# A change to a kernel

A Trainium2 kernel in raw Bass. Each change is traced through the code before it is run; then its result is given, and at the end why.

## The inputs

From the reference program:

~~~python
D_MODEL = 1024
BATCH = 1
SEQ = 512
DEPTH = 1
PLE_DIM = 256
SSD_WIDTH = D_MODEL // 2
ATT_WIDTH = D_MODEL - SSD_WIDTH
MIX_WIDTH = SSD_WIDTH + ATT_WIDTH
SSD_HEAD_DIM = 64
SSD_HEADS = SSD_WIDTH // SSD_HEAD_DIM
SSD_GROUPS = 2
SSD_STATE = 128
SSD_CONV = 4
SSD_CHUNK = 128
SSD_CONV_CH = SSD_WIDTH + 2 * SSD_GROUPS * SSD_STATE
SSD_NORM_EPS = 1e-5
ATT_HEAD_DIM = 64
ATT_HEADS = ATT_WIDTH // (2 * ATT_HEAD_DIM)
Q_BLOCK = 128
SUBLN_EPS = 1e-5
OFF_Z = 0
OFF_XBC = OFF_Z + SSD_WIDTH
OFF_DT = OFF_XBC + SSD_CONV_CH
OFF_Q = OFF_DT + SSD_HEADS
OFF_K = OFF_Q + ATT_WIDTH
OFF_V = OFF_K + ATT_WIDTH
IN_PROJ = OFF_V + ATT_WIDTH
N_EXPERTS = 32
TOP_K = 4
D_EXPERT = D_MODEL
SWIGLU_LIMIT = 7.0
SWIGLU_ALPHA = 1.702
EXPERT_BLOCK = 128
NORM_EPS = 1e-6
kernel_name = 'hybrid_ssd_diffattn_moe_ple'
~~~

The reference program's inputs, by name, type and shape:

~~~text
x: float32 [1, 512, 1024]
p: float32 [1, 1, 512, 256]
g_mix: float32 [1, 1024]
w_in: float32 [1, 1024, 3080]
conv_w: float32 [1, 4, 1024]
conv_b: float32 [1, 1024]
dt_bias: float32 [1, 8]
a_log: float32 [1, 8]
d_skip: float32 [1, 8]
ssd_norm_w: float32 [1, 512]
lam_q1: float32 [1, 64]
lam_k1: float32 [1, 64]
lam_q2: float32 [1, 64]
lam_k2: float32 [1, 64]
subln_w: float32 [1, 128]
w_out: float32 [1, 1024, 1024]
g_ffn: float32 [1, 1024]
w_router: float32 [1, 1024, 32]
b_router: float32 [1, 32]
w_up: float32 [1, 32, 1024, 2048]
b_up: float32 [1, 32, 2048]
w_down: float32 [1, 32, 1024, 1024]
b_down: float32 [1, 32, 1024]
g_ple: float32 [1, 1024]
w_ple_gate: float32 [1, 1024, 1024]
w_ple_proj: float32 [1, 256, 1024]
g_final: float32 [1024]
~~~

## The kernel

This version passes the check below. Parts that the changes do not touch are left out, as marked.

~~~python
import math
from contextlib import ExitStack
import concourse.bass as bass
from concourse import mybir
F32 = mybir.dt.float32
F32R = mybir.dt.float32r
I32 = mybir.dt.int32
U32 = mybir.dt.uint32
ALU = mybir.AluOpType
ACT = mybir.ActivationFunctionType
AX = mybir.AxisListType.X
P = 128
BANK = 512
# ... lines 14 to 21 left out
N_PARAMS = 8
# ... lines 23 to 25 left out
def hybrid_ssd_diffattn_moe_ple_kernel(
    nc, x, p, g_mix, w_in, conv_w, conv_b, dt_bias, a_log, d_skip, ssd_norm_w,
    lam_q1, lam_k1, lam_q2, lam_k2, subln_w, w_out, g_ffn, w_router, b_router,
    w_up, b_up, w_down, b_down, g_ple, w_ple_gate, w_ple_proj, g_final, out,
):
    T, D = x.shape[1], x.shape[2]
    NT = T // P
    KD = D // P
    PLE = p.shape[3]
    SSD_W = ssd_norm_w.shape[1]
    NH = dt_bias.shape[1]
    HP = SSD_W // NH
    NG = 2
    HG = NH // NG
# ... lines 40 to 42 left out
    CT = CH // P
    XT = SSD_W // P
    ATT_W = D - SSD_W
    AH = 4
    DH = lam_q1.shape[1]
    VH = 2 * DH
    E = w_router.shape[2]
    TOPK = 4
    OFF_Z, OFF_XBC = 0, SSD_W
    OFF_DT = OFF_XBC + CH
    OFF_Q = OFF_DT + NH
    OFF_K = OFF_Q + ATT_W
    OFF_V = OFF_K + ATT_W
    B = P
    EXTRA = T * TOPK // B
# ... lines 58 to 61 left out
    UP_CHUNKS, DOWN_CHUNKS = KD, KD // 2
# ... lines 63 to 65 left out
    SPLITS = UP_SPLIT + DOWN_SPLIT
    PARTS = 3
    assert len(SPLITS) % PARTS == 0 and len(DOWN_SPLIT) == PARTS
# ... lines 69 to 74 stand in the diff
    hn_rows = nc.dram_tensor("hn_rows", (T, D), F32).ap()
    y_rows = nc.dram_tensor("y_rows", (T * TOPK, D), F32).ap()
    x_v = x.rearrange("b (j p) d -> p (b j) d", p=P)
# ... lines 78 to 80 left out
    w_in_v = w_in.rearrange("o (k p) n -> p (o k) n", p=P)
# ... lines 82 to 85 left out
    with ctx:
        place = {}
        def sb(name, shape, dt=F32):
            place[name] = -(-nc.sbuf_base // 32) * 32
            return ctx.enter_context(nc.sbuf_tensor(name, shape, dt))
        def sem(name):
            return ctx.enter_context(nc.semaphore(name))
        ring = sb("ring", [P, SLOTS, SLOT])
        xres = sb("xres", [P, NT, D])
        hT = sb("hT", [P, KD, T])
        xbcT = sb("xbcT", [P, CT, T])
        qkT = sb("qkT", [P, 2 * AH, T])
        zs = sb("zs", [P, NT, SSD_W])
        vt = sb("vt", [P, NT, ATT_W])
        work = sb("work", [P, 4608])
        ident = sb("ident", [P, P])
        upper = sb("upper", [P, P])
        strict = sb("strict", [P, P])
        ones = sb("ones", [P, P])
        attmask = sb("attmask", [P, P])
# ... lines 106 to 112 stand in the diff
        alog = sb("alog", [P, NH])
        dskip = sb("dskip", [P, NH])
        normw = sb("normw", [P, SSD_W])
# ... lines 116 to 121 stand in the diff
        ssq = sb("ssq", [P, 20])
        rstd = sb("rstd", [P, 20])
        dts = sb("dts", [P, 12, NT * NH])
# ... lines 125 to 137 left out
        def over(name, host, at, cols):
            return nc.alloc_sbuf_tensor_at(name, [P, cols], F32R, offset=place[host] + 4 * at)
        w_hi = [over(f"w_hi{b}", "ring", (RING + 2 * b) * SLOT, SLOT) for b in range(PARTS)]
# ... lines 141 to 146 stand in the diff
        bias_tab = over("bias_tab", "hT", 0, 3 * D)
        up_hot = sb("up_hot", [2 * E, B], F32R)
        down_hot = sb("down_hot", [2 * E, B], F32R)
        def carve(buf, at, shape):
            n = 1
            for s in shape:
                n *= s
            v = buf[:, at:at + n]
            if len(shape) == 2:
                v = v.rearrange("p (a b) -> p a b", a=shape[0])
            if len(shape) == 3:
# ... lines 158 to 163 stand in the diff
        b_tok = carve(work, 3 * SSD_W, [NG * NS])
        cb_mask = carve(work, 3 * SSD_W + 256, [NG, P])
        seg = carve(work, 4 * SSD_W, [NH, P])
        prevT = carve(work, 6 * SSD_W, [SSD_W])
        yrow = carve(work, 7 * SSD_W, [SSD_W])
        ysq = carve(work, 8 * SSD_W, [SSD_W])
        probs = carve(work, 0, [2, 2, T])
        wgt = carve(work, 4 * T, [2, T])
        wgtT = carve(work, 6 * T, [2, T])
        logits = carve(work, 2048, [NT, E])
        top8 = carve(work, 2176, [NT, 8])
        topi_u = carve(work, 2208, [NT * 8]).bitcast(U32).rearrange("p (a b) -> p a b", a=NT)
        topi = carve(work, 2240, [NT, 8])
        chosen = carve(work, 2272, [NT, E])
        rankv = carve(work, 2400, [NT, E])
        onehot = carve(work, 2528, [NT, E])
        small = carve(work, 2656, [64])
        counts = carve(work, 2720, [E])
        extra = carve(work, 2752, [E])
        cum = carve(work, 2784, [E])
        blk_e = carve(work, 2816, [EXTRA])
        blk_b = carve(work, 2848, [EXTRA])
        sel = carve(work, 2880, [EXTRA, E])
        sel2 = carve(work, 2880 + EXTRA * E, [EXTRA, E])
# ... lines 188 to 190 left out
        gate_s, up_s, sig_s = [carve(qk_flat, q * D, [D]) for q in range(3)]
        bias_rows = qk_flat[:, D:4 * D]
        x_whole = carve(vt_flat, 0, [len(UP_WHOLE), B])
        a_whole = carve(vt_flat, 2 * B, [2 * len(DOWN_WHOLE), B])
        gfin = vt_flat[:, D:2 * D]
        wrt = carve(zs_flat, 0, [KD, E])
        gffn = zs_flat[:, KD * E:KD * E + D]
        xg = zs_flat[:, 0:D]
        yg = zs_flat[:, D:2 * D]
        slot_hot = carve(work, 0, [NT, B])
        hT_flat = hT[:, :, :].rearrange("p a b -> p (a b)")
        xbc_flat = xbcT[:, :, :].rearrange("p a b -> p (a b)")
        p_rows = carve(vt_flat, 0, [NT, PLE])
        pT = carve(hT_flat, 3 * D, [2, T])
        w_proj_s = carve(work, 2 * D, [2, D])
        pw = carve(hT_flat, 0, [NT, D])
        gple = vt_flat[:, 0:D]
        sig_t = carve(qk_flat, D, [2, D])
        squares = carve(qk_flat, 0, [D])
        lam_prod = carve(work, 4 * D, [2, DH])
        lamv = carve(work, 4 * D + 2 * DH, [4, DH])
        iota_i = work[:, 4 * D + 6 * DH:4 * D + 6 * DH + P].bitcast(I32)
        osq = xbcT[:, 0, :]
        orow = xbcT[:, NT:2 * NT, :]
        out_row = carve(zs_flat, 0, [2, D])
        def dense(slot):
            return ring[:, slot, :].rearrange("p (k n) -> p k n", k=KD)
        ps = ctx.enter_context(nc.psum_tensor("ps", [P, 8, BANK], F32))
        x_loaded = [sem(f"x_loaded{j}") for j in range(NT)]
        gain_loaded = sem("gain_loaded")
        params_loaded = sem("params_loaded")
# ... lines 222 to 226 left out
        slot_loaded = [sem(f"slot_loaded{s}") for s in range(SLOTS)]
        up_loaded = [sem(f"up_loaded{k}") for k in range(UP_CHUNKS)]
        down_loaded = [sem(f"down_loaded{c}") for c in range(DOWN_CHUNKS)]
        consts_ready = sem("consts_ready")
        squared = sem("squared")
# ... lines 232 to 237 stand in the diff
        bias_ready = sem("bias_ready")
        projected = sem("projected")
# ... lines 240 to 336 left out
        N_PROJ_CH = CT
        G_Z = CT
# ... lines 339 to 344 stand in the diff
            if k in UP_WHOLE:
                eng.wait_ge(up_used, i * UP_CHUNKS + k + 1)
# ... lines 347 to 357 left out
        def _(sp):
            for j in range(NT):
                sp.dma_start(xres[:, j, :], x_v[:, j, :]).then_inc(x_loaded[j], 16)
            sp.wait_ge(gain_loaded, 16)
# ... lines 362 to 372 stand in the diff
                             ).then_inc(up_loaded[k], 16)
            def load_down(e, c):
                rows = slice(c * 2 * P, (c + 1) * 2 * P)
                src = (w_down[0, e, rows, :] if isinstance(e, int)
# ... lines 377 to 388 stand in the diff
            sp.dma_start(gffn, g_ffn.to_broadcast([P, D])).then_inc(gffn_loaded, 16)
            sp.wait_ge(attended, UNITS)
            for q in range(2):
                rows = slice(q * E, (q + 1) * E)
                sp.dma_start(bias_rows[rows, 0:2 * D], b_up[0]).then_inc(bias_rows_loaded, 16)
                sp.dma_start(bias_rows[rows, 2 * D:3 * D], b_down[0]).then_inc(bias_rows_loaded, 16)
            sp.dma_start(p_rows, p.rearrange("o b (j p) c -> p (o b j) c", p=P)).then_inc(p_loaded, 16)
            sp.dma_start(gfin, g_final.rearrange("(a n) -> a n", a=1).to_broadcast([P, D])).then_inc(tail_loaded, 16)
            for j in range(NT):
                sp.wait_ge(normed, NT + j + 1)
                sp.dma_start(hn_v[:, j, :], hrow[:, j % 2, :]).then_inc(hn_stored[j], 16)
            def load_block(i, e, before):
                for k in range(UP_CHUNKS):
                    if k >= RING:
                        wait_up_free(sp, i, k - RING)
                    elif k + RING < UP_CHUNKS:
                        wait_up_free(sp, i - 1, k + RING)
                    elif is_static(i, 2):
# ... lines 407 to 429 left out
            for c in range(4):
# ... lines 431 to 434 left out
                sp.dma_start(ring[:, c, :].rearrange("p (f n) -> p f n", f=2),
                             w_gate_v[:, 2 * c:2 * c + 2, :]).then_inc(slot_loaded[c], 16)
            sp.wait_ge(down_used, (n - 1) * DOWN_CHUNKS + 1)
            sp.dma_start(gple, g_ple.to_broadcast([P, D])).then_inc(gple_loaded, 16)
            sp.wait_ge(scattered, n * 16)
            for j in range(NT):
# ... lines 441 to 443 left out
                sp.dma_start(ring[:, s:s + 2, :].rearrange("p a n -> p (a n)"), y_v[j]).then_inc(y_loaded[j % Y_BUFS], 16)
# ... lines 445 to 450 left out
        def _(pool):
# ... lines 452 to 476 left out
            pool.reg_mov(last_token, T - 1)
            last_row = pool.alloc_register("last_row")
            pool.reg_mov(last_row, T * TOPK - 1)
# ... lines 480 to 511 left out
        def _(act):
# ... lines 513 to 515 left out
                steps += 1
                ins.then_inc(act_step, 1)
                act.wait_ge(act_step, steps)
# ... lines 519 to 525 stand in the diff
                    act.dma_start(convw_t[:, k, :], conv_w[0, k].rearrange("(t p) -> p t", p=P)).then_inc(params_loaded, 16)
                act.dma_start(dtb[:], row(dt_bias)).then_inc(params_loaded, 16)
                act.dma_start(alog[:], row(a_log)).then_inc(params_loaded, 16)
            def load_late_params():
                with nc.allow_non_contiguous_dma(reason="small parameters by partition"):
                    for dst, src in ((dskip[:], d_skip), (normw[:], ssd_norm_w),
                                     (lamv[:, 0, :], lam_q1), (lamv[:, 1, :], lam_k1), (lamv[:, 2, :], lam_q2),
                                     (lamv[:, 3, :], lam_k2), (subln[:], subln_w), (brt[:], b_router)):
                        act.dma_start(dst, row(src)).then_inc(late_params_loaded, 16)
            def square_of_tile(col, j):
                if col >= 1:
                    act.wait_ge(squared, col)
                nc.scalar.activation(squares, xres[:, j, :], ACT.Square,
                                     accum_out=ssq[:, col:col + 1]).then_inc(squared, 1)
# ... lines 540 to 555 stand in the diff
            nc.scalar.activation(dts[:, 4, :], dts[:, 3, :], ACT.Ln).then_inc(dt_l, 1)
            act.wait_ge(lam_dots, 1)
            nc.scalar.activation(lam_s[:, 2:4], lam_s[:, 0:2], ACT.Exp).then_inc(lam_exps, 1)
            def copy_group(g):
                act.wait_ge(projected, g + 1)
                bank = ps[:, g % 2, :]
                if g < G_QK:
                    ins = nc.scalar.activation(zs[:, g - G_Z, :], bank, ACT.Silu)
                elif g < G_QK + AH:
                    ins = nc.scalar.activation(qkT[:, g - G_QK, :], bank, ACT.Copy, scale=float(DH) ** -0.5)
                elif g < G_V:
                    ins = nc.scalar.activation(qkT[:, g - G_QK, :], bank, ACT.Copy)
                else:
                    ins = nc.scalar.activation(vt[:, g - G_V, :], bank, ACT.Copy)
# ... lines 570 to 575 stand in the diff
            for c in range(NT):
                act.wait_ge(seg_ready, c + 1)
                nc.scalar.activation(seg, seg, ACT.Exp).then_inc(seg_exp, 1)
# ... lines 579 to 584 stand in the diff
                    act.wait_ge(y_root, c)
                for q in range(NG):
                    ins = nc.scalar.activation(ysq[:, q * half:(q + 1) * half], yrow[:, q * half:(q + 1) * half],
                                               ACT.Square, accum_out=ssq[:, 16 + q:17 + q])
                    ins.then_inc(y_squared, 1)
                act.wait_ge(y_mean, c + 1)
# ... lines 591 to 596 stand in the diff
                                     ACT.Copy).then_inc(mix_copied, 1)
            def exp_unit(u):
                nk = (u // AH + 1) * P
# ... lines 600 to 607 left out
            def copy_w(u):
# ... lines 609 to 612 left out
                nc.scalar.activation(wgtT[:, u % 2, 0:nk], ps[:, 4 + u % 2, 0:nk], ACT.Copy).then_inc(w_copied, 1)
# ... lines 614 to 620 left out
            def copy_o(b):
                act.wait_ge(mix_turned, NT + b + 1)
                nc.scalar.activation(hT[:, XT:KD, b * P:(b + 1) * P], ps[:, 6 + b % 2, :].rearrange("p (k t) -> p k t", k=AH),
                                     ACT.Copy).then_inc(mix_copied, 1)
# ... lines 625 to 640 left out
            def split_hi(i, q, after_loop=False):
# ... lines 642 to 648 left out
                elif is_static(i, 1):
# ... lines 650 to 655 left out
                if is_up:
                    act.wait_ge(up_loaded[chunk], 16 * (i + 1))
                    nc.scalar.activation(w_hi[b][:], ring[:, chunk % RING, :], ACT.Copy).then_inc(up_hi, 1)
                else:
                    act.wait_ge(down_loaded[chunk], 16 * i)
                    nc.scalar.activation(w_hi[b][:], ring[:, 2 + chunk, :], ACT.Copy).then_inc(down_hi, 1)
# ... lines 662 to 664 left out
            def copy_y(i):
# ... lines 666 to 668 left out
                nc.scalar.activation(yg.rearrange("p (a n) -> p a n", a=2), ps[:, 4:6, :], ACT.Copy).then_inc(y_ready, 1)
            turned = ps[:, 6:8, :].rearrange("p a (k n) -> p (a k) n", n=B)
            def copy_x(i):
                act.wait_ge(x_turned, i + 1)
                nc.scalar.activation(x_whole, turned[:, UP_WHOLE[0]:KD:UP_WHOLE[1] - UP_WHOLE[0], :], ACT.Copy).then_inc(xT_hi_ready, 1)
                nc.scalar.activation(xT_hi, turned, ACT.Copy).then_inc(xT_hi_ready, 1)
            def copy_a(i):
                act.wait_ge(a_turned, i + 1)
                nc.scalar.activation(a_whole, turned[:, 0:2 * len(DOWN_WHOLE), :], ACT.Copy).then_inc(aT_hi_ready, 1)
                nc.scalar.activation(aT_hi, turned, ACT.Copy).then_inc(aT_hi_ready, 1)
# ... lines 679 to 694 left out
            nc.scalar.activation(bias_tab[0:2 * E, :], bias_rows[0:2 * E, :], ACT.Copy).then_inc(bias_hi, 1)
# ... lines 696 to 707 left out
            copy_a(n_blocks - 1)
            for q in range(len(UP_SPLIT), len(SPLITS)):
# ... lines 710 to 716 stand in the diff
                b = 2 * (j % 2)
                nc.scalar.activation(pw[:, j, :].rearrange("p (a n) -> p a n", a=2), ps[:, b:b + 2, :], ACT.Copy).then_inc(pw_copied, 1)
# ... lines 719 to 730 left out
            def copy_gate_input(j):
                act.wait_ge(norm_turned, 2 * NT + j + 1)
                b = 4 + 2 * (j % 2)
                nc.scalar.activation(gT[j % 2][0], ps[:, b:b + 2, :].rearrange("p a (k t) -> p (a k) t", k=4),
                                     ACT.Copy).then_inc(gT_hi_ready, 1)
# ... lines 736 to 762 left out
        def _(pe):
            mm = nc.tensor.matmul
            def turn_rows(stage, j):
                s = stage * NT + j
                pe.wait_ge(normed, s + 1)
                if s % NT >= 2:
                    pe.wait_ge(norm_copied, s - 1)
                for k in range(KD):
                    last = nc.tensor.transpose(ps[:, 4 + 2 * (j % 2) + k // 4, (k % 4) * P:(k % 4 + 1) * P],
                                               hrow[:, j % 2, k * P:(k + 1) * P], ident[:])
                last.then_inc(norm_turned, 1)
# ... lines 774 to 776 left out
            def project(g):
                if g >= 2:
                    if g - 2 < G_Z:
                        pe.wait_ge(conv_done, g - 1)
# ... lines 781 to 815 stand in the diff
            mm(ps[:, 3, 0:NT * NH], upper[:], adt, start=True, stop=True)
            mm(ps[:, 3, NT * NH:2 * NT * NH], ones[:], adt, start=True, stop=True).then_inc(cum_ready, 1)
            def ssd_turn(c):
                tok = slice(c * P, (c + 1) * P)
# ... lines 820 to 826 left out
                for t in range(XT):
                    nc.tensor.transpose(ps[:, 2, t * P:(t + 1) * P], xbcT[:, t, tok], ident[:])
                for q in range(NG):
                    nc.tensor.transpose(ps[:, 3, q * P:(q + 1) * P], xbcT[:, XT + q, tok], ident[:])
                for q in range(NG):
                    mm(ps[:, 3, (NG + q) * P:(NG + q + 1) * P], xbcT[:, XT + q, tok], xbcT[:, XT + NG + q, tok],
                       start=True, stop=True)
                for h in range(NH):
                    last = mm(ps[:, 4 + h // HG, (h % HG) * P:(h % HG + 1) * P],
                              dts[:, 6, c * NH + h:c * NH + h + 1].to_broadcast([P, P]), upper[:], start=True, stop=True)
                last.then_inc(ssd_turned, 1)
            def ssd_sum(c):
                tok = slice(c * P, (c + 1) * P)
# ... lines 840 to 842 left out
                for h in range(NH):
                    mm(ps[:, 6, h * HP:(h + 1) * HP], seg[:, h, :], xdt[:, h * HP:(h + 1) * HP], start=True, stop=True)
                if c >= 1:
                    for q in range(NG):
                        mm(ps[:, 7, q * HG * HP:(q + 1) * HG * HP], xbcT[:, XT + NG + q, tok],
                           prevT[:, q * HG * HP:(q + 1) * HG * HP], start=True, stop=True)
                for q in range(NG):
                    last = mm(ps[:, 2, q * HG * HP:(q + 1) * HG * HP], b_tok[:, q * NS:(q + 1) * NS],
                              xdec[:, q * HG * HP:(q + 1) * HG * HP], start=True, stop=True)
                last.then_inc(ssd_summed, 1)
            g = G_QK
            for c in range(NT):
                ssd_turn(c)
                for _ in range(PER_CHUNK - 1):
                    project(g)
                    g += 1
                ssd_sum(c)
                project(g)
                g += 1
            for c in range(NT):
# ... lines 863 to 867 left out
                for t in range(XT):
                    last = nc.tensor.transpose(ps[:, 6 + c % 2, t * P:(t + 1) * P], zs[:, c, t * P:(t + 1) * P], ident[:])
                last.then_inc(mix_turned, 1)
            pe.wait_ge(proj_copied, N_GROUPS - G_Z)
            def score(u):
                b, h = u // AH, u % AH
                nk = (b + 1) * P
                for j in range(2):
                    if u >= 2:
                        pe.wait_ge(expd, 2 * (u - 2) + j + 1)
                    half = slice(j * DH, (j + 1) * DH)
                    mm(ps[:, (u % 2) * 2 + j, 0:nk], qkT[half, h, b * P:(b + 1) * P], qkT[half, AH + h, 0:nk],
                       start=True, stop=True).then_inc(scored, 1)
            def turn_w(u):
# ... lines 882 to 885 left out
                for k in range(b + 1):
                    last = nc.tensor.transpose(ps[:, 4 + u % 2, k * P:(k + 1) * P], wgt[:, u % 2, k * P:(k + 1) * P], ident[:])
                last.then_inc(w_turned, 1)
            def attend(u):
# ... lines 890 to 896 left out
                for k in range(b + 1):
                    last = mm(ps[:, 6 + b % 2, h * VH:(h + 1) * VH], wgtT[:, u % 2, k * P:(k + 1) * P],
                              vt[:, k, h * VH:(h + 1) * VH], start=(k == 0), stop=(k == b))
                last.then_inc(attended, 1)
            def turn_o(b):
# ... lines 902 to 904 left out
                for h in range(AH):
                    last = nc.tensor.transpose(ps[:, 6 + b % 2, h * P:(h + 1) * P], orow[:, b, h * VH:(h + 1) * VH], ident[:])
# ... lines 907 to 916 left out
            def project_mix(j, ks):
                for c in range(4):
                    w = dense(OUT_SLOT + c)
                    for k in ks:
                        last = mm(ps[:, 2 * (j % 2) + c // 2, (c % 2) * WCOL:(c % 2 + 1) * WCOL],
                                  hT[:, k, j * P:(j + 1) * P], w[:, k, :], start=(k == 0 and c % 2 == 0),
# ... lines 923 to 929 stand in the diff
            turn_o(1)
            for j in range(NT):
# ... lines 932 to 934 left out
                last = project_mix(j, range(XT if j == 0 else 0, KD))
# ... lines 936 to 942 left out
            pe.wait_ge(norm_copied, 2 * NT)
            pe.wait_ge(mixed_added, NT)
            pe.wait_ge(router_loaded, 16)
            for j in range(NT):
                for k in range(KD):
                    last = mm(ps[:, 0, j * E:(j + 1) * E], xbcT[:, k, j * P:(j + 1) * P], wrt[:, k, :],
                              start=(k == 0), stop=(k == KD - 1))
            last.then_inc(routed, 1)
            pe.wait_ge(p_loaded, 16)
            for j in range(NT):
                for k in range(2):
                    last = nc.tensor.transpose(ps[:, 2 + k, j * P:(j + 1) * P], p_rows[:, j, k * P:(k + 1) * P], ident[:])
            last.then_inc(p_turned, 1)
            pe.wait_ge(chosen_ready, 1)
            for j in range(NT):
                for i in range(j + 1):
                    mm(ps[:, 1, j * E:(j + 1) * E], (strict if i == j else ones)[:], chosen[:, i, :],
                       start=(i == 0), stop=(i == j))
            for i in range(NT):
                last = mm(ps[:, 1, NT * E:(NT + 1) * E], ones[:], chosen[:, i, :], start=(i == 0), stop=(i == NT - 1))
            last.then_inc(placed, 1)
            def sum_idx(i):
# ... lines 965 to 969 left out
                for j in range(NT):
                    last = mm(ps[:, 6, 0:1], slot_hot[:, j, :], val_tab[:, j, bass.ds(i, 1)], start=(j == 0), stop=(j == NT - 1))
                last.then_inc(idx_summed, 1)
            def turn_rows_of(rows, done):
                for k in range(KD):
                    last = nc.tensor.transpose(ps[:, 6 + k // 4, (k % 4) * B:(k % 4 + 1) * B], rows[:, k * P:(k + 1) * P], ident[:])
                last.then_inc(done, 1)
# ... lines 977 to 1058 left out
            def project_p(j):
                if j >= 2:
                    pe.wait_ge(pw_copied, j - 1)
                for h in range(2):
                    for k in range(2):
                        last = mm(ps[:, 2 * (j % 2) + h, :], pT[:, k, j * P:(j + 1) * P], w_proj_s[:, k, h * BANK:(h + 1) * BANK],
                                  start=(k == 0), stop=(k == 1))
                last.then_inc(pw_done, 1)
            def project_gate(j, chunks):
                if chunks[0] == 0:
                    pe.wait_ge(norm_copied, 2 * NT + j + 1)
# ... lines 1070 to 1073 left out
                hi, lo = gT[j % 2]
                for c in chunks:
                    if j == 0:
                        pe.wait_ge(gate_lo_ready, c + 1)
                    for f in range(2):
                        k = 2 * c + f
                        for part, (x_part, w_part) in enumerate(((hi, gate_hi[c]), (lo, gate_hi[c]), (hi, gate_lo[c]))):
                            for h in range(2):
                                last = mm(ps[:, 2 * (j % 2) + h, :], x_part[:, k, :], w_part[:, f * D + h * BANK:f * D + (h + 1) * BANK],
                                          start=(k == 0 and part == 0), stop=(k == KD - 1 and part == 2))
# ... lines 1084 to 1095 left out
        def _(dve):
# ... lines 1097 to 1103 left out
            def heads(table):
                return table.unsqueeze(2).to_broadcast([P, NH, HP])
            def by_head(a):
                return a.rearrange("p (h e) -> p h e", h=NH)
            def rms(col, n, eps):
                dve.wait_ge(squared, col + 1)
                v.tensor_scalar(ssq[:, col:col + 1], ssq[:, col:col + 1], 1.0 / n, eps, ALU.mult, ALU.add).then_inc(scaled, 1)
                dve.wait_ge(rooted, col + 1)
                link(v.reciprocal(rstd[:, col:col + 1], rstd[:, col:col + 1]))
            def norm_rows(stage, j, col=None):
                s = stage * NT + j
                col = s if col is None else col
                rms(col, D, NORM_EPS)
                if j >= 2:
# ... lines 1118 to 1147 stand in the diff
                link(v.tensor_scalar(xbcT[:, t, :], u, convw_t[:, CONV - 1, t:t + 1], convb_t[:, t:t + 1], ALU.mult, ALU.add))
                for k in range(CONV - 1):
                    back = CONV - 1 - k
                    ins = v.scalar_tensor_tensor(xbcT[:, t, back:T], u[:, 0:T - back], convw_t[:, k, t:t + 1],
                                                 xbcT[:, t, back:T], ALU.mult, ALU.add)
# ... lines 1153 to 1160 stand in the diff
                                 dtb[:].unsqueeze(1).to_broadcast([P, NT, NH]), ALU.add))
            link(v.tensor_scalar(d[2], d[0], -1.0, None, ALU.mult))
            v.tensor_tensor(d[1], d[0], d[2], ALU.min).then_inc(dt_pre, 1)
# ... lines 1164 to 1177 left out
            v.tensor_tensor(d[6].rearrange("p (j h) -> p j h", h=NH), d[0].rearrange("p (j h) -> p j h", h=NH),
                            alog[:].unsqueeze(1).to_broadcast([P, NT, NH]), ALU.mult).then_inc(adt_ready, 1)
# ... lines 1180 to 1188 left out
            link(v.tensor_tensor(lam_s[:, 0:1], lam_s[:, 2:3], lam_s[:, 3:4], ALU.subtract))
# ... lines 1190 to 1192 left out
            link(v.tensor_copy(dts[:, 8, :], ps[:, 3, 0:NHT]))
            link(v.tensor_copy(dts[:, 10, :], ps[:, 3, NHT:2 * NHT]))
# ... lines 1195 to 1200 stand in the diff
            for c in range(NT):
                dve.wait_ge(ssd_turned, c + 1)
                link(v.tensor_copy(xs_tok, ps[:, 2, :]))
                link(v.tensor_copy(b_tok, ps[:, 3, 0:NG * NS]))
                v.tensor_tensor(cb_mask, ps[:, 3, NG * NS:].rearrange("p (q l) -> p q l", q=NG),
                                upper[:].unsqueeze(1).to_broadcast([P, NG, P]), ALU.mult).then_inc(ssd_read, 1)
                dve.wait_ge(ssd_read, c + 1)
                for h in range(NH):
                    ins = v.tensor_scalar(seg[:, h, :], ps[:, 4 + h // HG, (h % HG) * P:(h % HG + 1) * P],
                                          dts[:, 11, c * NH + h:c * NH + h + 1], 0.0, ALU.add, ALU.min)
                    if h < NH - 1:
# ... lines 1212 to 1217 left out
                for q in range(NG):
                    ins = v.tensor_tensor(seg[:, q * HG:(q + 1) * HG, :], seg[:, q * HG:(q + 1) * HG, :],
                                          cb_mask[:, q:q + 1, :].to_broadcast([P, HG, P]), ALU.mult)
# ... lines 1221 to 1241 left out
                link(v.reciprocal(att_s[:, 0, 0:NG], rstd[:, 16:16 + NG]))
                for q in range(NG):
                    cols = slice(q * half, (q + 1) * half)
                    ins = v.scalar_tensor_tensor(zs[:, c, cols], yrow[:, cols], att_s[:, 0, q:q + 1], normw[:, cols],
                                                 ALU.mult, ALU.mult)
# ... lines 1247 to 1252 stand in the diff
                nk = (b + 1) * P
                for j in range(2):
# ... lines 1255 to 1259 left out
            def weigh(u):
# ... lines 1261 to 1268 left out
                v.scalar_tensor_tensor(wgt[:, u % 2, 0:nk], probs[:, u % 2, 0, 0:nk], a[:, 4:5], wgt[:, u % 2, 0:nk],
                                       ALU.mult, ALU.subtract).then_inc(weighed, 1)
# ... lines 1271 to 1273 left out
            def norm_o(b):
                for h in range(AH):
                    cols = slice(h * VH, (h + 1) * VH)
                    ins = v.scalar_tensor_tensor(orow[:, b, cols], orow[:, b, cols], o_inv[:, b * AH + h:b * AH + h + 1],
# ... lines 1278 to 1296 left out
            for j in range(NT):
                dve.wait_ge(mixed, j + 1)
                xj = xres[:, j, :].rearrange("p (a n) -> p a n", a=2)
# ... lines 1300 to 1307 stand in the diff
                for j in range(NT):
                    ins = v.tensor_scalar(slot_hot[:, j, :], iota[:, 0:B], pos_tab[:, j, bass.ds(i, 1)], None, ALU.is_equal)
# ... lines 1310 to 1320 left out
            def copy_x(i):
                dve.wait_ge(xT_hi_ready, 2 * (i + 1))
                v.tensor_tensor(xT_lo, turned, xT_hi, ALU.subtract).then_inc(xT_ready, 1)
            def copy_a(i):
                dve.wait_ge(aT_hi_ready, 2 * (i + 1))
                v.tensor_tensor(aT_lo, turned, aT_hi, ALU.subtract).then_inc(aT_ready, 1)
            def split_lo(i, q):
                chunk, b = SPLITS[q], q % PARTS
                if q < len(UP_SPLIT):
                    dve.wait_ge(up_hi, i * len(UP_SPLIT) + q + 1)
                    v.tensor_tensor(w_lo[b][:], ring[:, chunk % RING, :], w_hi[b][:], ALU.subtract).then_inc(up_lo, 1)
                else:
                    q -= len(UP_SPLIT)
                    dve.wait_ge(down_hi, (i - 1) * len(DOWN_SPLIT) + q + 1)
                    v.tensor_tensor(w_lo[b][:], ring[:, 2 + chunk, :], w_hi[b][:], ALU.subtract).then_inc(down_lo, 1)
            def mark_expert(i, dst, done):
                expert = float(i) if isinstance(i, int) else block_expert_f[0:2 * E, bass.ds(i, 1)]
                v.tensor_scalar(dst[:], expert_of[0:2 * E, :].to_broadcast([2 * E, B]), expert, None, ALU.is_equal).then_inc(done, 1)
# ... lines 1339 to 1346 left out
            def clamp(i):
                dve.wait_ge(up_used, UP_CHUNKS * (i + 1))
                four = [g_or_u.rearrange("p (a n) -> p a n", a=4) for g_or_u in (gate_s, up_s)]
                v.tensor_scalar(four[0], ps[:, 0:4, 0:BANK:2], SWIGLU_LIMIT, None, ALU.min).then_inc(gate_clamped, 1)
                v.tensor_scalar(four[1], ps[:, 0:4, 1:BANK:2], -SWIGLU_LIMIT, SWIGLU_LIMIT, ALU.max, ALU.min).then_inc(up_clamped, 1)
# ... lines 1352 to 1434 left out
            v.tensor_tensor(bias_tab[E:2 * E, :], bias_rows[E:2 * E, :], bias_tab[E:2 * E, :], ALU.subtract).then_inc(bias_ready, 1)
            split_lo(0, 0)
            dve.wait_ge(routed, 1)
            v.tensor_tensor(logits, ps[:, 0, 0:NT * E].rearrange("p (j e) -> p j e", e=E),
                            brt[:].unsqueeze(1).to_broadcast([P, NT, E]), ALU.add).then_inc(logits_read, 1)
# ... lines 1440 to 1444 left out
            v.tensor_tensor(gates[:], top8[:, :, 0:TOPK], top8[:, :, 0:1].to_broadcast([P, NT, TOPK]),
                            ALU.subtract).then_inc(top_shifted, 1)
            link(v.tensor_copy(topi, topi_u))
            for r in range(TOPK):
                dst = chosen if r == 0 else onehot
# ... lines 1450 to 1471 left out
            dve.wait_ge(norm_turned, 2 * NT)
# ... lines 1473 to 1494 left out
            def split_gate(c):
                dve.wait_ge(gate_hi_ready, c + 1)
                v.tensor_tensor(gate_lo[c][:], ring[:, c, :], gate_hi[c][:], ALU.subtract).then_inc(gate_lo_ready, 1)
# ... lines 1498 to 1511 left out
            def copy_gate_input(j):
                dve.wait_ge(gT_hi_ready, j + 1)
                b = 4 + 2 * (j % 2)
                v.tensor_tensor(gT[j % 2][1], ps[:, b:b + 2, :].rearrange("p a (k t) -> p (a k) t", k=4), gT[j % 2][0],
                                ALU.subtract).then_inc(norm_copied, 1)
            def add_ple(j):
                dve.wait_ge(gate_sig, j + 1)
                link(v.tensor_tensor(sig_t[:, j % 2, :], pw[:, j, :], sig_t[:, j % 2, :], ALU.mult))
                v.tensor_tensor(xres[:, j, :], xres[:, j, :], sig_t[:, j % 2, :], ALU.add).then_inc(ple_added, 1)
            def norm_x3(j):
# ... lines 1522 to 1525 left out
                v.scalar_tensor_tensor(out_row[:, j % 2, :], xres[:, j, :], rstd[:, s:s + 1], gfin, ALU.mult, ALU.mult).then_inc(out_ready, 1)
# ... lines 1527 to 1565 left out
~~~

## The check

Each version is built for the chip and then run in the instruction-level simulator with its race detector on. The run must end, and the outputs must be finite and agree with the reference within bounds. A version can fail by a data race, a semaphore race, a deadlock, NaN or inf, wrong values, a read of memory that it has not written, or a refusal by the build. The simulator fills memory that was never written with NaN and refuses most reads of bytes that still belong to an earlier tile.

## Change 1, to the kernel above

~~~diff
--- before.py
+++ after.py
@@ -69,6 +69,8 @@
     SLOT = 2048
     SLOTS = 12
     RING = 6
+    IN_CHUNKS, IN_RING = 12, 4
+    IN_PARTS = 3
     OUT_SLOT = 8
     Y_BUFS = 2
     WCOL = SLOT // KD
@@ -106,7 +108,6 @@
         iota = sb("iota", [P, P])
         token4_i = sb("token4_i", [P, NT], I32)
         token4 = sb("token4", [P, NT])
-        gmix_t = sb("gmix_t", [P, KD])
         convw_t = sb("convw_t", [P, CONV, CT])
         convb_t = sb("convb_t", [P, CT])
         dtb = sb("dtb", [P, NH])
@@ -116,6 +117,8 @@
         subln = sb("subln", [P, VH])
         brt = sb("brt", [P, E])
         wdt = sb("wdt", [P, KD, NH])
+        wdt_hi = sb("wdt_hi", [P, KD, NH], F32R)
+        wdt_lo = sb("wdt_lo", [P, KD, NH], F32R)
         expert_of = sb("expert_of", [P, 1])
         expert_tmp = sb("expert_tmp", [P, 1])
         expert_i = sb("expert_i", [P, 1], I32)
@@ -141,6 +144,10 @@
         w_lo = [over(f"w_lo{b}", "ring", (RING + 2 * b + 1) * SLOT, SLOT) for b in range(PARTS)]
         xT_hi, xT_lo, aT_hi, aT_lo = [over(name, "xbcT", q * D, D).ap().rearrange("p (k n) -> p k n", n=B)
                                       for q, name in enumerate(("xT_hi", "xT_lo", "aT_hi", "aT_lo"))]
+        in_hi = [over(f"in_hi{b}", "ring", (IN_RING + 2 * b) * SLOT, SLOT) for b in range(IN_PARTS)]
+        in_lo = [over(f"in_lo{b}", "ring", (IN_RING + 2 * b + 1) * SLOT, SLOT) for b in range(IN_PARTS)]
+        h_hi = over("h_hi", "hT", 0, KD * T).ap().rearrange("p (k t) -> p k t", k=KD)
+        h_lo = over("h_lo", "ring", (IN_RING + 2 * IN_PARTS) * SLOT, KD * T).ap().rearrange("p (k t) -> p k t", k=KD)
         gate_lo = [over(f"gate_lo{c}", "ring", c * SLOT, SLOT) for c in range(4)]
         gate_hi = [w_hi[1], w_lo[1], w_hi[2], w_lo[2]]
         gT = [(xT_hi, xT_lo), (aT_hi, aT_lo)]
@@ -158,6 +165,8 @@
                 v = v.rearrange("p (a b c) -> p a b c", a=shape[0], b=shape[1])
             return v
         hrow = carve(work, 0, [2, D])
+        gmix = carve(work, 2 * D, [D])
+        dt_rows = work[0:NH, 3 * D:3 * D + T]
         xs_tok = carve(work, 0, [SSD_W])
         xdt = carve(work, SSD_W, [SSD_W])
         xdec = carve(work, 2 * SSD_W, [SSD_W])
@@ -232,6 +241,13 @@
         scaled = sem("scaled")
         rooted = sem("rooted")
         normed = sem("normed")
+        h_hi_ready = sem("h_hi_ready")
+        in_hi_ready = sem("in_hi_ready")
+        in_lo_ready = sem("in_lo_ready")
+        wdt_hi_ready = sem("wdt_hi_ready")
+        wdt_lo_ready = sem("wdt_lo_ready")
+        dt_by_head = sem("dt_by_head")
+        dt_rows_ready = sem("dt_rows_ready")
         norm_turned = sem("norm_turned")
         norm_copied = sem("norm_copied")
         bias_hi = sem("bias_hi")
@@ -339,6 +355,8 @@
         G_QK = G_Z + NT
         G_V = G_QK + 2 * AH
         N_GROUPS = G_V + NT
+        Z_CHUNKS, V_CHUNKS = (4, 5), (10, 11)
+        G_IN = [2 * m + 2 for m in range(4)] + [G_QK] * 2 + [G_QK + 2 * m + 2 for m in range(4)] + [N_GROUPS] * 2
         PER_CHUNK = (N_GROUPS - G_QK) // NT
         UNITS = NT * AH
         def wait_up_free(eng, i, k):
@@ -362,11 +380,19 @@
             sp.wait_ge(params_loaded, 16 * N_PARAMS)
             def load_dense(slot, src, col):
                 sp.dma_start(dense(slot), src[:, :, col:col + WCOL]).then_inc(slot_loaded[slot], 16)
-            cols = ([OFF_XBC + WCOL * i for i in range(4)] + [OFF_Z + WCOL * i for i in range(2)]
-                    + [OFF_Q + WCOL * i for i in range(2)] + [OFF_K + WCOL * i for i in range(2)]
-                    + [OFF_V + WCOL * i for i in range(2)])
-            for s, col in enumerate(cols):
-                load_dense(s, w_in_v, col)
+            for m in range(IN_CHUNKS):
+                if m >= IN_RING:
+                    sp.wait_ge(in_lo_ready, m - IN_RING + 1)
+                slot = m % IN_RING
+                if m in Z_CHUNKS or m in V_CHUNKS:
+                    first, at = (Z_CHUNKS[0], OFF_Z) if m in Z_CHUNKS else (V_CHUNKS[0], OFF_V)
+                    ks = slice((m - first) * KD // 2, (m - first + 1) * KD // 2)
+                    sp.dma_start(ring[:, slot, :].rearrange("p (k n) -> p k n", n=BANK),
+                                 w_in_v[:, ks, at:at + BANK]).then_inc(slot_loaded[slot], 16)
+                elif m < Z_CHUNKS[0]:
+                    load_dense(slot, w_in_v, OFF_XBC + WCOL * m)
+                else:
+                    load_dense(slot, w_in_v, OFF_Q + WCOL * (m - Z_CHUNKS[1] - 1))
             def load_up(e, k):
                 sp.dma_start(ring[:, k % RING, :], w_up[0, e, k * P:(k + 1) * P, :] if isinstance(e, int)
                              else w_up[0, bass.ds(e, 1), k * P:(k + 1) * P, :].rearrange("a p n -> (a p) n")
@@ -377,12 +403,14 @@
                        else w_down[0, bass.ds(e, 1), rows, :].rearrange("a q n -> (a q) n"))
                 sp.dma_start(ring[:, 2 + c, :].rearrange("p (f n) -> p f n", f=2),
                              src.rearrange("(f p) n -> p f n", p=P)).then_inc(down_loaded[c], 16)
-            done = ([2 * i + 2 for i in range(4)] + [G_QK] * 2 + [G_QK + 2 * i + 2 for i in range(4)] + [N_GROUPS] * 2)
             for k in range(RING):
-                sp.wait_ge(projected, done[k])
+                if k < IN_RING:
+                    sp.wait_ge(in_lo_ready, IN_CHUNKS - IN_RING + k + 1)
+                else:
+                    sp.wait_ge(projected, G_IN[9])
                 load_up(0, k)
+            sp.wait_ge(projected, N_GROUPS)
             for c in range(4):
-                sp.wait_ge(projected, done[OUT_SLOT + c])
                 load_dense(OUT_SLOT + c, w_out_v, WCOL * c)
             sp.wait_ge(mix_turned, NT)
             sp.dma_start(wrt, w_router.rearrange("o (k p) e -> p (o k) e", p=P)).then_inc(router_loaded, 16)
@@ -519,7 +547,7 @@
             def row(v):
                 return v.to_broadcast([P, v.shape[1]])
             with nc.allow_non_contiguous_dma(reason="small parameters by partition"):
-                act.dma_start(gmix_t[:], g_mix.rearrange("o (k p) -> p (o k)", p=P)).then_inc(gain_loaded, 16)
+                act.dma_start(gmix, row(g_mix)).then_inc(gain_loaded, 16)
                 act.dma_start(wdt[:], w_in_v[:, :, OFF_DT:OFF_DT + NH]).then_inc(params_loaded, 16)
                 act.dma_start(convb_t[:], conv_b.rearrange("o (k p) -> p (o k)", p=P)).then_inc(params_loaded, 16)
                 for k in range(CONV):
@@ -540,16 +568,36 @@
             def root_of_tile(col):
                 act.wait_ge(scaled, col + 1)
                 nc.scalar.activation(rstd[:, col:col + 1], ssq[:, col:col + 1], ACT.Sqrt).then_inc(rooted, 1)
+            def copy_h(j):
+                act.wait_ge(norm_turned, j + 1)
+                b = 4 + 2 * (j % 2)
+                nc.scalar.activation(h_hi[:, :, j * P:(j + 1) * P], ps[:, b:b + 2, :].rearrange("p a (k t) -> p (a k) t", k=4),
+                                     ACT.Copy).then_inc(h_hi_ready, 1)
+            def split_in(m):
+                if m >= IN_PARTS:
+                    act.wait_ge(projected, G_IN[m - IN_PARTS])
+                act.wait_ge(slot_loaded[m % IN_RING], 16 * (m // IN_RING + 1))
+                nc.scalar.activation(in_hi[m % IN_PARTS][:], ring[:, m % IN_RING, :], ACT.Copy).then_inc(in_hi_ready, 1)
             for j in range(NT):
                 act.wait_ge(x_loaded[j], 16)
                 square_of_tile(j, j)
                 root_of_tile(j)
+                if 1 <= j < 3:
+                    copy_h(j - 1)
+            split_in(0)
+            copy_h(2)
+            copy_h(3)
+            split_in(1)
             load_late_params()
             act.wait_ge(params_loaded, 16 * N_PARAMS)
+            nc.scalar.activation(wdt_hi[:], wdt[:], ACT.Copy).then_inc(wdt_hi_ready, 1)
+            split_in(2)
             link(nc.scalar.activation(alog[:], alog[:], ACT.Exp))
             for t in range(CT):
                 act.wait_ge(conv_done, t + 1)
                 nc.scalar.activation(xbcT[:, t, :], xbcT[:, t, :], ACT.Silu).then_inc(conv_silu, 1)
+                if t % 2:
+                    split_in(IN_PARTS + t // 2)
             act.wait_ge(dt_pre, 1)
             nc.scalar.activation(dts[:, 2, :], dts[:, 1, :], ACT.Exp).then_inc(dt_e, 1)
             act.wait_ge(dt_u, 1)
@@ -570,6 +618,8 @@
                 ins.then_inc(proj_copied, 1)
             for g in range(G_Z, G_QK):
                 copy_group(g)
+            split_in(7)
+            split_in(8)
             act.wait_ge(cum_args, 1)
             nc.scalar.activation(dts[:, 8:11, :], dts[:, 8:11, :], ACT.Exp).then_inc(cum_exp, 1)
             g = G_QK
@@ -579,6 +629,8 @@
                 for _ in range(PER_CHUNK - 1):
                     copy_group(g)
                     g += 1
+                if c == 1:
+                    split_in(10)
                 act.wait_ge(y_gated, c + 1)
                 half = SSD_W // NG
                 if c >= 1:
@@ -591,6 +643,10 @@
                 nc.scalar.activation(rstd[:, 16:16 + NG], ssq[:, 16:16 + NG], ACT.Sqrt).then_inc(y_root, 1)
                 copy_group(g)
                 g += 1
+                if c == 0:
+                    split_in(9)
+                elif c == 1:
+                    split_in(11)
             for c in range(NT):
                 act.wait_ge(mix_turned, c + 1)
                 nc.scalar.activation(hT[:, 0:XT, c * P:(c + 1) * P], ps[:, 6 + c % 2, :].rearrange("p (k t) -> p k t", k=XT),
@@ -710,7 +766,7 @@
                 split_hi(n_blocks, q, after_loop=True)
             copy_y(n_blocks - 1)
             def split_gate(c):
-                act.wait_ge(slot_loaded[c], 32)
+                act.wait_ge(slot_loaded[c], 16 * (IN_CHUNKS // IN_RING + 1))
                 nc.scalar.activation(gate_hi[c][:], ring[:, c, :], ACT.Copy).then_inc(gate_hi_ready, 1)
             def copy_pw(j):
                 act.wait_ge(pw_done, j + 1)
@@ -781,35 +837,38 @@
                     else:
                         pe.wait_ge(proj_copied, g - 1 - G_Z)
                 bank = ps[:, g % 2, :]
-                if g < G_Z or G_QK <= g < G_V:
-                    t = g if g < G_Z else g - G_QK + 12
-                    slot = t // 2
-                    w = dense(slot)
-                    if t % 2 == 0:
-                        pe.wait_ge(slot_loaded[slot], 16)
-                    for k in range(KD):
-                        last = mm(bank, w[:, k, (t % 2) * P:(t % 2 + 1) * P], hT[:, k, :], start=(k == 0), stop=(k == KD - 1))
+                by_channel = g < G_Z or G_QK <= g < G_V
+                if by_channel:
+                    chunks, q = ((g if g < G_Z else g - G_QK + 12) // 2,), g % 2
                 else:
-                    first, j = (4, g - G_Z) if g < G_QK else (10, g - G_V)
-                    if j == 0:
-                        pe.wait_ge(slot_loaded[first], 16)
-                        pe.wait_ge(slot_loaded[first + 1], 16)
-                    for s in range(2):
-                        w = dense(first + s)
-                        for k in range(KD):
-                            last = mm(ps[:, g % 2, s * WCOL:(s + 1) * WCOL], hT[:, k, j * P:(j + 1) * P], w[:, k, :],
-                                      start=(k == 0), stop=(k == KD - 1))
+                    chunks, j = (Z_CHUNKS, g - G_Z) if g < G_QK else (V_CHUNKS, g - G_V)
+                pe.wait_ge(in_lo_ready, chunks[-1] + 1)
+                for k in range(KD):
+                    if by_channel:
+                        hi, lo = [w[chunks[0] % IN_PARTS][:, k * WCOL + q * P:k * WCOL + (q + 1) * P] for w in (in_hi, in_lo)]
+                        parts = ((hi, h_hi[:, k, :]), (lo, h_hi[:, k, :]), (hi, h_lo[:, k, :]))
+                    else:
+                        b, at = chunks[2 * k // KD] % IN_PARTS, (k % (KD // 2)) * BANK
+                        hi, lo = h_hi[:, k, j * P:(j + 1) * P], h_lo[:, k, j * P:(j + 1) * P]
+                        w_h, w_l = in_hi[b][:, at:at + BANK], in_lo[b][:, at:at + BANK]
+                        parts = ((hi, w_h), (lo, w_h), (hi, w_l))
+                    for part, (stationary, moving) in enumerate(parts):
+                        last = mm(bank, stationary, moving, start=(k == 0 and part == 0), stop=(k == KD - 1 and part == 2))
                 last.then_inc(projected, 1)
             pe.wait_ge(norm_copied, NT)
             for g in range(CT):
                 project(g)
-            pe.wait_ge(params_loaded, 16 * N_PARAMS)
-            for j in range(NT):
-                for k in range(KD):
-                    last = mm(ps[:, 2, j * NH:(j + 1) * NH], hT[:, k, j * P:(j + 1) * P], wdt[:, k, :],
-                              start=(k == 0), stop=(k == KD - 1))
+            pe.wait_ge(wdt_lo_ready, 1)
+            for k in range(KD):
+                for part, (w, h) in enumerate(((wdt_hi, h_hi), (wdt_lo, h_hi), (wdt_hi, h_lo))):
+                    last = mm(ps[0:NH, 2, :], w[:, k, :], h[:, k, :], start=(k == 0 and part == 0), stop=(k == KD - 1 and part == 2))
+            last.then_inc(dt_by_head, 1)
+            project(G_Z)
+            pe.wait_ge(dt_rows_ready, 1)
+            for j in range(NT):
+                last = nc.tensor.transpose(ps[:, 2, j * NH:(j + 1) * NH], dt_rows[:, j * P:(j + 1) * P], ident[0:NH, 0:NH])
             last.then_inc(dt_projected, 1)
-            for g in range(G_Z, G_QK):
+            for g in range(G_Z + 1, G_QK):
                 project(g)
             pe.wait_ge(adt_ready, 1)
             adt = dts[:, 6, :]
@@ -923,7 +982,7 @@
                                   stop=(k == KD - 1), skip_group_check=True)
                 return last
             for c in range(4):
-                pe.wait_ge(slot_loaded[OUT_SLOT + c], 32)
+                pe.wait_ge(slot_loaded[OUT_SLOT + c], 16)
             pe.wait_ge(expd, 2 * UNITS)
             project_mix(0, range(XT))
             turn_o(0)
@@ -1118,30 +1177,34 @@
                     dve.wait_ge(norm_turned, s - 1)
                 if stage == 1 and j >= 2:
                     dve.wait_ge(hn_stored[j - 2], 16)
-                if stage:
-                    gain = gffn if stage == 1 else gple
-                    ins = v.scalar_tensor_tensor(hrow[:, j % 2, :], xres[:, j, :], rstd[:, col:col + 1], gain, ALU.mult, ALU.mult)
-                else:
-                    ins = v.tensor_scalar(hrow[:, j % 2, :], xres[:, j, :], rstd[:, col:col + 1], None, ALU.mult)
-                ins.then_inc(normed, 1)
-            def norm_copy(stage, j, dst, gain):
-                s = stage * NT + j
-                dve.wait_ge(norm_turned, s + 1)
+                v.scalar_tensor_tensor(hrow[:, j % 2, :], xres[:, j, :], rstd[:, col:col + 1], (gmix, gffn, gple)[stage],
+                                       ALU.mult, ALU.mult).then_inc(normed, 1)
+            def split_h(j):
+                dve.wait_ge(h_hi_ready, j + 1)
                 b = 4 + 2 * (j % 2)
-                src = ps[:, b:b + 2, :].rearrange("p a (k t) -> p (a k) t", k=4)
-                if gain is None:
-                    ins = v.tensor_copy(dst[:, :, j * P:(j + 1) * P], src)
-                else:
-                    ins = v.tensor_tensor(dst[:, :, j * P:(j + 1) * P], src,
-                                          gain[:].unsqueeze(2).to_broadcast([P, KD, P]), ALU.mult)
-                ins.then_inc(norm_copied, 1)
+                v.tensor_tensor(h_lo[:, :, j * P:(j + 1) * P], ps[:, b:b + 2, :].rearrange("p a (k t) -> p (a k) t", k=4),
+                                h_hi[:, :, j * P:(j + 1) * P], ALU.subtract).then_inc(norm_copied, 1)
+            def split_in(m):
+                dve.wait_ge(in_hi_ready, m + 1)
+                v.tensor_tensor(in_lo[m % IN_PARTS][:], ring[:, m % IN_RING, :], in_hi[m % IN_PARTS][:], ALU.subtract).then_inc(in_lo_ready, 1)
+            def norm_copy(j):
+                dve.wait_ge(norm_turned, NT + j + 1)
+                b = 4 + 2 * (j % 2)
+                v.tensor_copy(xbcT[:, :, j * P:(j + 1) * P],
+                              ps[:, b:b + 2, :].rearrange("p a (k t) -> p (a k) t", k=4)).then_inc(norm_copied, 1)
             dve.wait_ge(gain_loaded, 16)
             norm_rows(0, 0)
-            for j in range(NT):
-                if j + 1 < NT:
-                    norm_rows(0, j + 1)
-                norm_copy(0, j, hT, gmix_t)
-            dve.wait_ge(params_loaded, 16 * N_PARAMS)
+            norm_rows(0, 1)
+            for j in range(2):
+                split_h(j)
+                norm_rows(0, j + 2)
+            split_in(0)
+            split_h(2)
+            split_h(3)
+            split_in(1)
+            split_in(2)
+            dve.wait_ge(wdt_hi_ready, 1)
+            v.tensor_tensor(wdt_lo[:], wdt[:], wdt_hi[:], ALU.subtract).then_inc(wdt_lo_ready, 1)
             for t in range(CT):
                 dve.wait_ge(projected, t + 1)
                 u = ps[:, t % 2, :]
@@ -1153,8 +1216,12 @@
                     if k < CONV - 2:
                         link(ins)
                 ins.then_inc(conv_done, 1)
+                if t % 2:
+                    split_in(IN_PARTS + t // 2)
             NHT = NT * NH
             d = [dts[:, i, :] for i in range(12)]
+            dve.wait_ge(dt_by_head, 1)
+            v.tensor_copy(dt_rows, ps[0:NH, 2, :]).then_inc(dt_rows_ready, 1)
             dve.wait_ge(dt_projected, 1)
             link(v.tensor_tensor(d[0].rearrange("p (j h) -> p j h", h=NH),
                                  ps[:, 2, 0:NHT].rearrange("p (j h) -> p j h", h=NH),
@@ -1195,6 +1262,8 @@
             link(v.tensor_scalar(dts[:, 11, :], d[8], -1.0, None, ALU.mult))
             v.tensor_tensor(dts[:, 9, :], d[10], d[8], ALU.subtract).then_inc(cum_args, 1)
             dve.wait_ge(cum_exp, 1)
+            split_in(7)
+            split_in(8)
             def hcol(i, c):
                 return dts[:, i, c * NH:(c + 1) * NH]
             half = SSD_W // NG
@@ -1247,6 +1316,11 @@
                     if q < NG - 1:
                         link(ins)
                 ins.then_inc(y_ssd_ready, 1)
+                if c == 0:
+                    split_in(9)
+                elif c == 1:
+                    split_in(10)
+                    split_in(11)
                 dve.wait_ge(y_ssd_ready, c + 1)
             def max_unit(u):
                 b = u // AH
@@ -1300,8 +1374,8 @@
                 v.tensor_tensor(xj, ps[:, 2 * (j % 2):2 * (j % 2) + 2, :], xj, ALU.add).then_inc(mixed_added, 1)
                 norm_rows(1, j)
                 if j >= 1:
-                    norm_copy(1, j - 1, xbcT, None)
-            norm_copy(1, NT - 1, xbcT, None)
+                    norm_copy(j - 1)
+            norm_copy(NT - 1)
             def hot(i):
                 if not isinstance(i, int) or i >= 1:
                     dve.wait_ge(idx_summed, i)
~~~

### Trace

1. Hunks in order.
- Constants IN_CHUNKS=12, IN_RING=4, IN_PARTS=3.
- `gmix_t` goes; F32R `wdt_hi`, `wdt_lo` come.
- Overlays: `in_hi` on ring slots 4, 6, 8, `in_lo` on 5, 7, 9, `h_lo` on 10 and 11, `h_hi` on `hT`.
- `gmix` at work 2048..3071, `dt_rows` on 8 partitions at work 3072..3583.
- Seven semaphores; tables Z_CHUNKS, V_CHUNKS, G_IN.
- SP streams 12 chunks through slots 0..3; the first `load_up` calls and the w_out loads get new waits.
- ACT: broadcast `gmix` DMA, `copy_h`, `split_in`, a `wdt_hi` copy; `split_gate` waits for 64.
- PE: three-part F32R projections, dt by head in bank 2 then transposed; w_out wait becomes 16.
- DVE: `split_h`, `split_in`, `wdt_lo`, the `dt_rows` copy; `norm_copy` serves stage 1 only.

2. Numbers. CT=8, so G_Z=8, G_QK=12, G_V=20, N_GROUPS=24, PER_CHUNK=3. G_IN = 2,4,6,8,12,12,14,16,18,20,24,24. A slot is 2048 floats. `h_lo` needs 8*512=4096 floats from slot 10, ending exactly at slot 12. `in_lo[2]` is slot 9. The overlays are disjoint from each other and from raw slots 0..3.

3. Can stage 0 stall? DVE runs norm 0, norm 1, split_h(0), norm 2, split_h(1), norm 3, split_in(0), split_h(2), split_h(3). ACT runs root 0, root 1, copy_h(0), root 2, copy_h(1), root 3, split_in(0), copy_h(2), copy_h(3). split_h(0) needs copy_h(0), which ACT reaches before root 2. split_h(1) needs copy_h(1), placed after root 2, whose `scaled` 3 comes from norm 2, already passed by DVE. Norm 3 needs root 3, after copy_h(1). PE turn 2 waits `norm_copied` 1 and turn 3 waits 2. No cycle.

4. PSUM banks 4..7 now have two readers. ACT copies a pair first, and DVE subtracts after `dve.wait_ge(h_hi_ready, j + 1)`. While ACT reads 6/7 for j=3, DVE may read 4/5 for j=2: different banks. PE rewrites 4/5 for j=2 only after `norm_copied` 1. The Trainium skill makes any two engines in one bank and quadrant a collision; these waits prevent it.

5. Raw ring. Load m>=4 waits `in_lo_ready` m-3, which is the split of m-4. m=4: waits 1, slot 0. m=8: waits 5. m=11: waits 8, slot 3. DVE's subtract follows ACT's copy of the same slot, so both readers have finished. ACT waits 16*(m//4+1): 16, 32, 48. Each slot's next DMA follows the complete landing of the previous one, so increments of two DMAs cannot mix at one wait.

6. Split buffers. split_in(m) waits `projected` G_IN[m-3]. m=3: 2 (groups 0,1 used chunk 0). m=6: 8. m=7: 12 and m=8: 12 (chunks 4 and 5 used by z groups 8..11). m=9: 14, m=10: 16, m=11: 18. Chunk 8 serves groups 16,17, so 18 is right. `in_lo` is written after `in_hi_ready`, which carries the same order.

7. Split order. ACT: 0,1,2, then 3,4,5,6 at t=1,3,5,7, then 7,8, then 9 at c=0, 10 in the middle of c=1, 11 at its end. DVE: the same sequence, so counts equal chunk indices plus one.

8. Does the conv phase deadlock? At t=1 ACT needs projected 2; conv 1 already needed it. At t=7 split 6 needs projected 8, and project(7) uses chunk 3, split at t=1. project(8) needs in_lo 6, from t=5, and conv_done 7. Closed.

9. Does the SSD phase deadlock? ACT splits 7 and 8 before waiting `cum_args`; DVE issues `cum_args` before its own splits, and ACT's part needs projected 12 and its chunk loads. At c=0 ACT copies group 14 and then splits 9; project(14) needs in_lo 8, done before the loop, and proj_copied 5, group 12. DVE's split 9 waits for that without holding PE. At c=1 split 10 needs projected 16, available before ssd_sum(1), so `y_gated` is not blocked. copy_group(17) needs projected 18, chunk 8 only. Then split 11 runs and DVE finishes both. project(18) needs 10, project(20) needs 12: both supplied by the end of c=1, before DVE's work for c=2. No cycle.

10. Addresses. Z chunk 4 loads k 0..3 and chunk 5 k 4..7 with rows of 512; PE takes `chunks[2 * k // KD]` and `(k % 4) * BANK`. Channel chunks use k*256+q*128 with q=g%2. Chunks 6..9 start at OFF_Q+0,256,512,768; 512 reaches OFF_K. Group 12 gives chunk 6, group 19 chunk 9. The hi/lo products pair x with w consistently, with one start and one stop per bank.

11. The dt path. Stationary [128,8], moving [128,512], output `ps[0:NH, 2, :]`: one full bank, legal. DVE copies it, PE waits `dt_rows_ready` and transposes [8,128] with an 8x8 identity into [128,8] columns of bank 2. DVE reads after `dt_projected`. `prevT` later overlays `dt_rows`, but DVE has by then passed `dt_projected`, which follows the PE reads. `gmix` lies under `seg`; its reader and the later writer are DVE, with `normed`, PE and `norm_copied` chains between.

12. Removed params waits. Does DVE read `convw_t` unguarded? ACT waits `params_loaded` 128 before `wdt_hi`, and DVE waits `wdt_hi_ready` before the first conv. N_PARAMS=8 still matches wdt, convb, four convw, dtb, alog; `gmix` counts on `gain_loaded`. PE waits `wdt_lo_ready`. Closed.

13. Reuse after projection. load_up k=0..3 waits in_lo 9..12, the split of chunks 8..11 in slots 0..3. k=4,5 overwrite `in_hi[0]`, `in_lo[0]`; the last user is chunk 9, groups 18,19, and the wait is 20. w_out into 8..11 waits 24, after all reads of `in_*[2]` and `h_lo`. Slots 8..11 have had no earlier `slot_loaded` increment, so 16 is right; slots 0..3 have 48, and the gate load makes 64. `w_hi[0]` over slot 6 is written by ACT; the call position is left out, but ACT copies group 23 before its mix copies. `hT` is rewritten after `mix_turned`, past all PE projections.

14. Operands and space. ACT and DVE write F32R as they do for w_hi/w_lo; no GpSimd access to PSUM appears. Growth is 512 bytes less 32; several allocations are left out, so the total cannot be formed. Three-term splitting leaves a small error; the Trainium skill does not give the float32r mantissa.

15. Weighing. No fault was found in order, counts or addresses. The riskiest access is ACT overwriting `in_hi[2]` for chunk 11 while PE may still read chunk 8; `act.wait_ge(projected, G_IN[m - IN_PARTS])` with 18 closes it. Remaining doubt is numerical error before the router and the unseen space total. The forecast is a pass.

Verdict before the run: it passes the check (chance of passing: 86 in 100).

### Result

The version passed the check.

## Why change 1 passed

A near version deadlocked:

~~~text
DeadlockException: Deadlock detected!
simulate(): machine quiescent with 10 timeline(s) still parked — deadlock:
  Core 0: ACT waits for DVE, DVE waits for ACT.
  The program has branches, so an instruction said to be still to come may never run.
  Core 0: ACT is stuck at I-580 (Activation, kernel.py:570): scaled (Sem137) is 2 and must be >= 3. DVE I-3624 (TensorScalarPtr, kernel.py:1169) would add 1, but comes 1 instruction after I-3622, where DVE is stuck; 13 more instructions would add to it.
[cut]
~~~

From that version to this one:

~~~diff
--- before.py
+++ after.py
@@ -583,6 +583,6 @@
                 square_of_tile(j, j)
                 root_of_tile(j)
-                if j >= 2:
-                    copy_h(j - 2)
+                if 1 <= j < 3:
+                    copy_h(j - 1)
             split_in(0)
             copy_h(2)
~~~

The easiest place to break is the handshake in the first norm stage, where ACT and DVE each hold work for the other. DVE runs `norm_rows(0, 0)`, `norm_rows(0, 1)`, then `split_h(0)`, whose `dve.wait_ge(h_hi_ready, j + 1)` needs `copy_h(0)`. Only afterwards does it run `norm_rows(0, 2)`, which gives `scaled` its third increment. On ACT, `if 1 <= j < 3: copy_h(j - 1)` places `copy_h(0)` after the second root and before the third, and `copy_h(1)` after the third and before the fourth. Each copy therefore comes before the root whose `scaled` increment DVE holds behind it.

The near version had `if j >= 2: copy_h(j - 2)`. There `copy_h(0)` follows `root_of_tile(2)`, which waits for `scaled` 3. DVE would supply that only after `split_h(0)`, which waits for `copy_h(0)`. The message shows this cycle: ACT stuck with `scaled` at 2 and 3 needed, the increment I-3624 lying behind I-3622, where DVE is stuck. I-3622 is likely the subtract of `split_h(0)`, since the printed text does not name its wait.

The deciding rule comes from the code's waits and each engine's program order; the message confirms it.

The trace in hindsight. The forecast was right. Step 3 decided it: it lists both queues and notes that "split_h(0) needs copy_h(0), which ACT reaches before root 2", the very order that the near version lost. Step 15 named the `in_hi[2]` overwrite as the riskiest access; that order also holds, since split 11 waits for `projected` 18 and chunk 8 serves groups 16 and 17. Step 13 rested partly on a left-out call position for `w_hi[0]`, and step 14 left the space total and the float32r mantissa open. The pass settles all three for the checker: it built, ran without a race and stayed within bounds. Behaviour on a chip was not run.

To carry over. When a copy on one engine is placed between steps of a two-engine handshake, write both queues in program order and check that the copy comes before any wait whose increment the other engine issues only after consuming that copy.
